# Order of the ScalarE steps for the last two heads at the end of the HGRN2 phase

A Trainium2 kernel in raw Bass, reviewed for correctness before it was run.

## The reference

~~~python
import jax, jax.numpy as jnp
from jax import lax
import numpy as np
D_MODEL = 2048
BATCH = 1
SEQ = 256
DEPTH = 2
DEC_BATCH = 1
DEC_SEQ = 32
PAST_LEN = 128
CHUNK = 64
SUB = 16
N_MIXERS = 2
N_HG_LAYERS = (DEPTH + 1) // 2
N_MLA_LAYERS = DEPTH // 2
HG_EXPAND = 128
HG_HEADS = D_MODEL // HG_EXPAND
HG_DK = HG_EXPAND
HG_DV = D_MODEL // HG_HEADS
HG_DIM = HG_HEADS * HG_DK
MLA_HEADS = 16
Q_LORA = 512
KV_LORA = 512
NOPE_DIM = 128
ROPE_DIM = 64
V_DIM = 128
ROPE_BASE = 10000.0
Q_BLOCK = 128
D_FF = 5632
CONV_K = 3
EPS = 1e-6
kernel_name = 'hybrid_hgrn2_mla_convffn_stream_step'
F32 = jnp.float32
def rms_norm(x, w):
    xf = x.astype(F32)
    y = xf * lax.rsqrt(jnp.mean(xf * xf, axis=-1, keepdims=True) + EPS)
    return (y * w.astype(F32)).astype(x.dtype)
def _gla_chunk(S, inp):
    q, k, v, logf = inp
    B, H, C, dk = q.shape
    ns = C // SUB
    b = jnp.cumsum(logf, axis=2)
    bs = b.reshape(B, H, ns, SUB, dk)
    qs = q.reshape(B, H, ns, SUB, dk)
    ks = k.reshape(B, H, ns, SUB, dk)
    vs = v.reshape(B, H, ns, SUB, -1)
    ref = jnp.concatenate([jnp.zeros_like(bs[:, :, :1, -1]), bs[:, :, :-1, -1]], axis=2)
    q_ref = qs * jnp.exp(bs - ref[:, :, :, None])
    blk = jnp.arange(ns)
    earlier = blk[None, :] < blk[:, None]
    expo = ref[:, :, :, None, None, :] - bs[:, :, None]
    k_ref = ks[:, :, None] * jnp.exp(jnp.where(earlier[:, :, None, None], expo, -jnp.inf))
    a_off = jnp.einsum('bhitk,bhijuk->bhitju', q_ref, k_ref)
    o = jnp.einsum('bhitju,bhjuv->bhitv', a_off, vs)
    pos = jnp.arange(SUB)
    causal = pos[None, :] <= pos[:, None]
    d_expo = bs[:, :, :, :, None, :] - bs[:, :, :, None, :, :]
    decay = jnp.exp(jnp.where(causal[:, :, None], d_expo, -jnp.inf))
    a_diag = jnp.einsum('bhitk,bhituk,bhiuk->bhitu', qs, decay, ks)
    o = o + jnp.einsum('bhitu,bhiuv->bhitv', a_diag, vs)
    o = o.reshape(B, H, C, -1) + jnp.einsum('bhck,bhkv->bhcv', q * jnp.exp(b), S)
    b_last = b[:, :, -1]
    S_new = jnp.exp(b_last)[..., None] * S + jnp.einsum(
        'bhck,bhcv->bhkv', k * jnp.exp(b_last[:, :, None] - b), v)
    return S_new, o
def hgrn2_recurrence(q, k, v, logf, S0):
    B, H, L, _ = q.shape
    n = -(-L // CHUNK)
    padw = ((0, 0), (0, 0), (0, n * CHUNK - L), (0, 0))
    q, k, v, logf = (jnp.pad(t, padw) for t in (q, k, v, logf))
    to_chunks = lambda t: jnp.moveaxis(t.reshape(B, H, n, CHUNK, t.shape[-1]), 2, 0)
    S, o = lax.scan(_gla_chunk, S0, (to_chunks(q), to_chunks(k), to_chunks(v), to_chunks(logf)))
    o = jnp.moveaxis(o, 0, 2).reshape(B, H, n * CHUNK, -1)[:, :, :L]
    return o, S
def hgrn2_mixer(h, S0, w_in, g_norm_w, w_out, lb):
    B, L, _ = h.shape
    q, f, i, g = jnp.split(h @ w_in, 4, axis=-1)
    heads = lambda t, d: t.reshape(B, L, HG_HEADS, d).transpose(0, 2, 1, 3).astype(F32)
    q = jax.nn.silu(heads(q, HG_DK))
    lb = lb.astype(F32).reshape(HG_HEADS, 1, HG_DK)
    fg = lb + (1.0 - lb) * jax.nn.sigmoid(heads(f, HG_DK))
    k = 1.0 - fg
    logf = jnp.log(fg)
    v = heads(i, HG_DV)
    o, S = hgrn2_recurrence(q, k, v, logf, S0.astype(F32))
    o = o.transpose(0, 2, 1, 3)
    o = rms_norm(o, g_norm_w) * jax.nn.silu(g.reshape(B, L, HG_HEADS, HG_DV).astype(F32))
    y = o.reshape(B, L, HG_HEADS * HG_DV).astype(h.dtype) @ w_out
    return y, S.astype(h.dtype)
def rope(x, pos):
    half = ROPE_DIM // 2
    inv = ROPE_BASE ** (-jnp.arange(half, dtype=F32) / half)
    ang = pos[:, None] * inv[None]
    shape = (ang.shape[0],) + (1,) * (x.ndim - 3) + (half,)
    cos = jnp.cos(ang).reshape(shape)
    sin = jnp.sin(ang).reshape(shape)
    xf = x.astype(F32)
    x1, x2 = xf[..., :half], xf[..., half:]
    return jnp.concatenate([x1 * cos - x2 * sin, x2 * cos + x1 * sin], axis=-1).astype(x.dtype)
def chunk_causal_attention(q_nope, q_pe, k_nope, k_pe, v, q_chunk, k_chunk):
    B, Lq, H, _ = q_nope.shape
    blk = Q_BLOCK if Lq % Q_BLOCK == 0 else Lq
    nb = Lq // blk
    scale = (NOPE_DIM + ROPE_DIM) ** -0.5
    def one_block(args):
        qn, qp, qc = args
        s = jnp.einsum('bqhd,bkhd->bhqk', qn, k_nope) + jnp.einsum('bqhr,bkr->bhqk', qp, k_pe)
        s = s.astype(F32) * scale
        s = jnp.where(k_chunk[None, :] <= qc[:, None], s, -jnp.inf)
        p = jax.nn.softmax(s, axis=-1).astype(v.dtype)
        return jnp.einsum('bhqk,bkhv->bqhv', p, v)
    split = lambda t: jnp.moveaxis(t.reshape((B, nb, blk) + t.shape[2:]), 1, 0)
    o = lax.map(one_block, (split(q_nope), split(q_pe), q_chunk.reshape(nb, blk)))
    return jnp.moveaxis(o, 0, 1).reshape(B, Lq, H, -1)
def mla_mixer(h, ckv_cache, kpe_cache, past, w_down, q_norm_w, kv_norm_w, w_uq, w_ukv, w_out):
    B, L, _ = h.shape
    qpos = past + jnp.arange(L)
    pos_f = qpos.astype(F32)
    down = h @ w_down
    c_q = rms_norm(down[..., :Q_LORA], q_norm_w)
    c_kv = rms_norm(down[..., Q_LORA:Q_LORA + KV_LORA], kv_norm_w)
    k_pe = rope(down[..., Q_LORA + KV_LORA:], pos_f)
    q = (c_q @ w_uq).reshape(B, L, MLA_HEADS, NOPE_DIM + ROPE_DIM)
    q_nope = q[..., :NOPE_DIM]
    q_pe = rope(q[..., NOPE_DIM:], pos_f)
    if ckv_cache is None:
        ckv_all, kpe_all = c_kv, k_pe
    else:
        ckv_all = jnp.concatenate([ckv_cache.astype(c_kv.dtype), c_kv], axis=1)
        kpe_all = jnp.concatenate([kpe_cache.astype(k_pe.dtype), k_pe], axis=1)
    Lk = ckv_all.shape[1]
    kv = (ckv_all @ w_ukv).reshape(B, Lk, MLA_HEADS, NOPE_DIM + V_DIM)
    k_nope, v = kv[..., :NOPE_DIM], kv[..., NOPE_DIM:]
    o = chunk_causal_attention(q_nope, q_pe, k_nope, kpe_all, v,
                               qpos // CHUNK, jnp.arange(Lk) // CHUNK)
    y = o.reshape(B, L, MLA_HEADS * V_DIM) @ w_out
    return y, c_kv, k_pe
def conv_ffn(h, buf, w_in, conv_w, conv_b, w_out):
    L = h.shape[1]
    u = h @ w_in
    ext = jnp.concatenate([buf.astype(u.dtype), u], axis=1)
    c = conv_b
    for j in range(CONV_K):
        c = c + conv_w[j] * ext[:, j:j + L]
    gate, up = jnp.split(c, 2, axis=-1)
    y = (jax.nn.silu(gate) * up) @ w_out
    return y, ext[:, L:]
def trunk(x, hg_states, ckv_caches, kpe_caches, conv_states, lower_bounds, norm_w,
          hgrn_w_in, hgrn_gnorm_w, hgrn_w_out, mla_w_down, mla_q_norm_w, mla_kv_norm_w,
          mla_w_uq, mla_w_ukv, mla_w_out, ffn_w_in, ffn_conv_w, ffn_conv_b, ffn_w_out):
    past = 0 if ckv_caches is None else ckv_caches.shape[2]
    new_hg, new_ckv, new_kpe, new_conv = [], [], [], []
    for layer in range(DEPTH):
        idx = layer // N_MIXERS
        h = rms_norm(x, norm_w[layer, 0])
        if layer % N_MIXERS == 0:
            m, s = hgrn2_mixer(h, hg_states[idx], hgrn_w_in[idx], hgrn_gnorm_w[idx],
                               hgrn_w_out[idx], lower_bounds[layer])
            new_hg.append(s)
        else:
            m, c, kp = mla_mixer(h,
                                 None if ckv_caches is None else ckv_caches[idx],
                                 None if kpe_caches is None else kpe_caches[idx],
                                 past, mla_w_down[idx], mla_q_norm_w[idx], mla_kv_norm_w[idx],
                                 mla_w_uq[idx], mla_w_ukv[idx], mla_w_out[idx])
            new_ckv.append(c)
            new_kpe.append(kp)
        x = x + rms_norm(m, norm_w[layer, 1])
        f, buf = conv_ffn(rms_norm(x, norm_w[layer, 2]), conv_states[layer], ffn_w_in[layer],
                          ffn_conv_w[layer], ffn_conv_b[layer], ffn_w_out[layer])
        new_conv.append(buf)
        x = x + rms_norm(f, norm_w[layer, 3])
    return x, jnp.stack(new_hg), jnp.stack(new_ckv), jnp.stack(new_kpe), jnp.stack(new_conv)
def setup_inputs(seed: int = 0) -> dict:
    key = jax.random.key(seed)
    ks = jax.random.split(key, 24)
    nrm = lambda k, shape, scale: jax.random.normal(k, shape, F32) * scale
    gain = lambda k, shape: 1.0 + 0.05 * jax.random.normal(k, shape, F32)
    return {
        'x_prompt': nrm(ks[0], (BATCH, SEQ, D_MODEL), 1.0),
        'x_sample': nrm(ks[1], (DEC_BATCH, DEC_SEQ, D_MODEL), 1.0),
        'state_hgrn': nrm(ks[2], (N_HG_LAYERS, DEC_BATCH, HG_HEADS, HG_DK, HG_DV), 0.5),
        'cache_ckv': nrm(ks[3], (N_MLA_LAYERS, DEC_BATCH, PAST_LEN, KV_LORA), 1.0),
        'cache_kpe': nrm(ks[4], (N_MLA_LAYERS, DEC_BATCH, PAST_LEN, ROPE_DIM), 1.0),
        'state_conv': nrm(ks[5], (DEPTH, DEC_BATCH, CONV_K - 1, 2 * D_FF), 1.0),
        'norm_w': gain(ks[6], (DEPTH, 4, D_MODEL)),
        'lb_logits': nrm(ks[7], (DEPTH + 1, HG_DIM), 0.1),
        'hgrn_w_in': nrm(ks[8], (N_HG_LAYERS, D_MODEL, 4 * HG_DIM), D_MODEL ** -0.5),
        'hgrn_gnorm_w': gain(ks[9], (N_HG_LAYERS, HG_DV)),
        'hgrn_w_out': nrm(ks[10], (N_HG_LAYERS, HG_HEADS * HG_DV, D_MODEL), (HG_HEADS * HG_DV) ** -0.5),
        'mla_w_down': nrm(ks[11], (N_MLA_LAYERS, D_MODEL, Q_LORA + KV_LORA + ROPE_DIM), D_MODEL ** -0.5),
        'mla_q_norm_w': gain(ks[12], (N_MLA_LAYERS, Q_LORA)),
        'mla_kv_norm_w': gain(ks[13], (N_MLA_LAYERS, KV_LORA)),
        'mla_w_uq': nrm(ks[14], (N_MLA_LAYERS, Q_LORA, MLA_HEADS * (NOPE_DIM + ROPE_DIM)), Q_LORA ** -0.5),
        'mla_w_ukv': nrm(ks[15], (N_MLA_LAYERS, KV_LORA, MLA_HEADS * (NOPE_DIM + V_DIM)), KV_LORA ** -0.5),
        'mla_w_out': nrm(ks[16], (N_MLA_LAYERS, MLA_HEADS * V_DIM, D_MODEL), (MLA_HEADS * V_DIM) ** -0.5),
        'ffn_w_in': nrm(ks[17], (DEPTH, D_MODEL, 2 * D_FF), D_MODEL ** -0.5),
        'ffn_conv_w': nrm(ks[18], (DEPTH, CONV_K, 2 * D_FF), CONV_K ** -0.5),
        'ffn_conv_b': nrm(ks[19], (DEPTH, 2 * D_FF), 0.02),
        'ffn_w_out': nrm(ks[20], (DEPTH, D_FF, D_MODEL), D_FF ** -0.5),
    }
def reference(x_prompt, x_sample, state_hgrn, cache_ckv, cache_kpe, state_conv, norm_w, lb_logits,
              hgrn_w_in, hgrn_gnorm_w, hgrn_w_out, mla_w_down, mla_q_norm_w, mla_kv_norm_w,
              mla_w_uq, mla_w_ukv, mla_w_out, ffn_w_in, ffn_conv_w, ffn_conv_b, ffn_w_out):
    lower_bounds = jnp.cumsum(jax.nn.softmax(lb_logits.astype(F32), axis=0), axis=0)
    bp = x_prompt.shape[0]
    hg0 = jnp.zeros((N_HG_LAYERS, bp, HG_HEADS, HG_DK, HG_DV), x_prompt.dtype)
    conv0 = jnp.zeros((DEPTH, bp, CONV_K - 1, 2 * D_FF), x_prompt.dtype)
    y_prompt, hg_p, ckv_p, kpe_p, conv_p = trunk(
        x_prompt, hg0, None, None, conv0, lower_bounds, norm_w,
        hgrn_w_in, hgrn_gnorm_w, hgrn_w_out, mla_w_down, mla_q_norm_w, mla_kv_norm_w,
        mla_w_uq, mla_w_ukv, mla_w_out, ffn_w_in, ffn_conv_w, ffn_conv_b, ffn_w_out)
    y_sample, hg_s, ckv_s, kpe_s, conv_s = trunk(
        x_sample, state_hgrn, cache_ckv, cache_kpe, state_conv, lower_bounds, norm_w,
        hgrn_w_in, hgrn_gnorm_w, hgrn_w_out, mla_w_down, mla_q_norm_w, mla_kv_norm_w,
        mla_w_uq, mla_w_ukv, mla_w_out, ffn_w_in, ffn_conv_w, ffn_conv_b, ffn_w_out)
    return (y_prompt, y_sample, hg_p, hg_s, ckv_p, ckv_s, kpe_p, kpe_s, conv_p, conv_s)
_drawn_inputs = setup_inputs
def setup_inputs(seed=0):
    import zlib
    import numpy as np
    out = dict(_drawn_inputs(seed))
    spreads = {}
    factors = {}
    for name, (base, spread) in spreads.items():
        noise = np.random.default_rng([zlib.crc32(name.encode()), seed]).standard_normal(out[name].shape)
        drawn = base * np.exp(spread * noise) if base else spread * noise
        out[name] = __import__('jax').numpy.asarray(drawn.astype(out[name].dtype))
    for name, factor in factors.items():
        out[name] = (out[name] * factor).astype(out[name].dtype)
    return out
~~~

## The kernel before

This version failed with a data race:

~~~text
RaceCondition: Single-core race (core 0)
READ(vtok) without proper synchronization with prior op WRITE(vtok) which is Activation instruction #624, but this READ is only synchronized with Activation instructions through #621.
Prior Instruction I-2462 : ACT Activation wait:S[h_v_turned]>=16 out=[dt.float32@vtok_set:[[384, 96], [1, 384]]] in=[dt.float32@bank4_set:[[512, 96], [1, 384]], 0, 1, 0] func=ActivationFunctionType.Copy  update:S[h_v_tok]++1
Current Instruction I-9221 :  PE Matmult out=[dt.float32@bank5_set:[[1536, 128], [1, 128]]] in=[dt.float32@vtok_set:[[384, 96], [1, 128]], dt.float32@ktok_set:[[512, 96], [1, 128]]] start_tensor_calc=True stop_tensor_calc=True tile_size=(128, 128) tile_position=(0, 0) 
~~~

Parts that the change does not touch are left out, as marked.

~~~python
import math
from contextlib import ExitStack
import concourse.bass as bass
from concourse import mybir
F32 = mybir.dt.float32
F32R = mybir.dt.float32r
U32 = mybir.dt.uint32
ALU = mybir.AluOpType
ACT = mybir.ActivationFunctionType
AX_X = mybir.AxisListType.X
P = 128
TP = 256
TS = 32
T = TP + TS
PAST = 128
TK = TP + PAST + TS
EPS = 1e-6
LEVELS = 7
RING = 4
UNITS = 8
LATENT = 4
EXP_LN_SET = 6
SILU_SET = 18
EXP_MAX = 2.0 ** 63
NEGATIVE = -1e30
def pieces(kt):
    return [(a, min(UNITS, kt - a)) for a in range(0, kt, UNITS)]
def trunk_program(nc, a):
    D = a["x"].shape[1] * P
    KT = D // P
    HEADS = KT
    FT = 2 * (a["w_fo"].shape[2] // P)
    HF = FT // 2
    PAIRS = HEADS // 2
    SCALE = float(P + 64) ** -0.5
    PK, PH = pieces(KT), pieces(HF)
# ... lines 37 to 51 left out
    CHUNKS = {name: chunks for name, _, chunks, _ in order}
    assert len(PK) == 2
    first4 = [(t, s, n) for s, n in PK for t in range(4)]
    FIRST = {name: first4 + CHUNKS[name][8:] for name in
             ("hgrn_in", "hgrn_out", "down", "mla_out", "ffn_in00", "ffn_in10")}
    FIRST["down"] = first4 + [(4, s, n) for s, n in PK] + [(t, s, n) for s, n in PK for t in range(5, 9)]
    DOWN = [8, 4, 5, 6, 7, 0, 1, 2, 3]
    NEXT = {order[n][0]: order[n + 1][0] for n in range(len(order) - 1)}
    TILES = {name: tiles for name, _, _, tiles in order}
# ... lines 61 to 77 left out
    with ExitStack() as ctx:
        def sb(name, shape, dt=F32):
            return ctx.enter_context(nc.sbuf_tensor(name, shape, dt))
        def sem(name):
            return ctx.enter_context(nc.semaphore(name))
        psum = [ctx.enter_context(nc.psum_tensor(f"bank{n}", [P, 512], F32)) for n in range(5)]
        scores3 = ctx.enter_context(nc.psum_tensor("bank5", [P, 3, 512], F32))
# ... lines 85 to 88 left out
        X = sb("X", [P, KT, T])
# ... lines 90 to 92 left out
        with ExitStack() as mixer:
            def sbm(name, shape, dt=F32):
                taken["mixer"] += 4 * math.prod(shape[1:])
                return mixer.enter_context(nc.sbuf_tensor(name, shape, dt))
# ... lines 97 to 104 left out
        EXT = T + 4
        with ExitStack() as ffn:
            def sbf(name, shape, dt=F32):
                taken["ffn"] += 4 * math.prod(shape[1:])
                return ffn.enter_context(nc.sbuf_tensor(name, shape, dt))
# ... lines 110 to 115 left out
        Y = sb("Y", [P, max(KT, 16), T])
# ... lines 117 to 140 left out
        LR, RSA, RSB = small[:, 0, :], small[:, 1, :], small[:, 2, :]
        H_HI = h_hi[:, 0:KT * T].rearrange("p (k t) -> p k t", t=T)
        H_LO = h_lo[:, 0:KT * T].rearrange("p (k t) -> p k t", t=T)
# ... lines 144 to 154 left out
        STAT = 5
        SUMS = KT.bit_length() - 1
        AHEAD = 3
        EARLY = [{}, {10: 4, 13: 5}, {10: 4, 13: 5}, {10: 4, 13: 5}]
        assert KT == 2 ** SUMS
        IN = "hgrn_in"
# ... lines 161 to 223 left out
                    if kk == a0.units - 1:
                        mm.then_inc(chunk_done, 1)
            for k in range(2, 8):
                gemm_chunk(pe, phase, 0, k, H_HI, H_LO, KT, (h_ready, KT * s) if k == 4 else None)
                if k == 6:
                    pe.wait_ge(x_summed, SUMS * (s + 1))
                    pe.matmul(psum[STAT][:, 0:T], ones[:], ssx[:], start=True, stop=True).then_inc(n_sum, 1)
        def gemm_late(pe, phase, part, hi, lo, done, counts):
            if part == 0:
                pe.wait_ge(evacuated, tile_number(phase, 0, 0))
            if part < 4:
                gemm_chunk(pe, phase, 0, part, hi, lo, KT)
            elif part < 8:
                ch = Chunk(phase, 0, part)
                pe.wait_ge(lo_done, ch.number + 1)
                if part == 4:
                    pe.wait_ge(done, counts[0])
                for kk in range(ch.start, KT - 2):
                    product(pe, psum[ch.tile][:, 0:T], ch, kk - ch.start, hi[:, kk, :], lo[:, kk, :], False, False)
            else:
                kk = KT - 2 + (part - 8)
                pe.wait_ge(done, counts[part - 7])
                for k in range(4, 8):
                    ch = Chunk(phase, 0, k)
                    mm = product(pe, psum[ch.tile][:, 0:T], ch, kk - ch.start, hi[:, kk, :], lo[:, kk, :], False, kk == KT - 1)
                    if kk == KT - 1:
                        mm.then_inc(chunk_done, 1)
        hg = ctx.enter_context(ExitStack())
        BL = 96
        NB = T // BL
        FINE, COARSE, SUBS = 8, 32, BL // 32
        EVEN, A0, B0, F0 = 0, 48, 48 + 192, 48 + 192 + 144
        OQ, AQ, BK, BQ, Z0, FK, FQ = 0, 48, 192, 288, 432, 480, 544
        assert NB * BL == T and TP % BL == 64 and TS == 32 and F0 + BL <= 512
        class HG:
            base = Y[:, :, :].rearrange("p k t -> p (k t)")
            Z = base[:, 0:LEVELS * T]
            W = 640
            ZB = Z[:, 0:NB * W].rearrange("p (b c) -> p b c", b=NB)
            o = LEVELS * T
            EX = base[:, o:o + 3 * T]
            SG = base[:, o + 3 * T:o + 6 * T]
            B = base[:, o + 6 * T:o + 7 * T]
            EB = base[:, o + 7 * T:o + 8 * T]
            EE = base[:, o + 8 * T:o + 9 * T]
        assert 16 * T >= (LEVELS + 9) * T and NB * HG.W <= LEVELS * T
        qk = row_tiles[:, 4:6, :].rearrange("p r t -> p (r t)")
        query = qk[:, 0:T].rearrange("p (b n) -> p b n", b=NB)
        key_a = qk[:, T:2 * T]
        att = lev[0:BL, 0, 0:T].rearrange("p (b t) -> p b t", b=NB)
        pair_mask = lev[:, 1, 0:BL // 2]
        on = yt[:, 0, :]
        o_sq = yt[:, 1, :]
        t1 = yt[:, 2, :]
        names = ["scaled", "exps", "clamped", "logs", "sigmoids", "fgates", "keys", "gates", "logf", "decays", "ends_exp", "diffs",
                 "diffs_exp", "odd_ready", "ke_ready", "pairs_ready", "v_turned", "v_tok", "k_turned", "k_tok", "levels_done",
                 "att_ready", "updates", "first_state", "second_state", "states", "zeroed", "o_raw", "o_squared", "o_summed", "o_logs", "o_rstd", "o_scaled",
                 "o_ready", "o_hi", "o_done", "s_loaded", "s_stored", "lb_ready"]
        S = {n: sem("h_" + n) for n in names}
        TR, SU, GS, OV = psum[4], psum[5], psum[6], psum[7]
        ENDS = [(0, BL), (BL, BL), (2 * BL, TP - 2 * BL), (TP, TS)]
        def halves(ap, m):
            v = ap.rearrange("p (b two m) -> p b two m", two=2, m=m)
            return v[:, :, 0, :], v[:, :, 1, :]
        def block_halves(ap, m):
            v = ap.rearrange("p b (s two m) -> p b s two m", two=2, m=m)
            return v[:, :, :, 0, :], v[:, :, :, 1, :]
        FINE_G = [(0, 0, 6), (1, 72, 4), (2, 120, 2)]
        COARSE_G = [(0, 0, 24), (1, 72, 16), (2, 120, 8)]
        def z_group(m, at, n):
            at += AQ if m == FINE else BQ
            return HG.ZB[:, :, at:at + (BL // m) * n].rearrange("p b (s m) -> p b s m", m=n)
        z_odd_q = HG.ZB[:, :, OQ:AQ]
        z_even_k = HG.ZB[:, :, Z0:FK].unsqueeze(3)
        z_coarse_k = HG.ZB[:, :, BK:BQ]
        def scope(ap, m):
            return ap.rearrange("p b (s m) -> p b s m", m=m)
        def far_parts(ap):
            return [(HG.ZB[:, 0:2, FQ:FQ + 64], ap[:, 0:2, 32:BL], 31), (HG.ZB[:, 0:2, FQ + 64:FQ + 96], ap[:, 0:2, 64:BL], 63),
                    (HG.ZB[:, 2:3, FQ:FQ + 32], ap[:, 2:3, 32:64], 31)]
        def far_keys(ap):
            return HG.ZB[:, :, FK:FQ].rearrange("p b (s m) -> p b s m", m=32), ap[:, :, 0:64].rearrange("p b (s m) -> p b s m", m=32)
        def by_block(ap):
            return ap.rearrange("p (b t) -> p b t", b=NB)
        def past_first(n):
            return not isinstance(n, int) or n > 0
        def values_out(act, r):
            act.wait_ge(chunk_done, last_chunk(IN, r, 2))
            if past_first(r):
                act.wait_ge(S["v_turned"], r)
            act.activation(vfm[:], psum[2][:, 0:T], ACT.Copy).then_inc(evacuated, 1)
        def gates_out(act, r):
            act.wait_ge(chunk_done, last_chunk(IN, r, 3))
            act.activation(graw[:], psum[3][:, 0:T], ACT.Copy).then_inc(evacuated, 1)
        def keys_by_token(act, t):
            act.wait_ge(S["k_turned"], t + 1)
            act.activation(ktok[0:BL, 0:2, :], TR[0:BL, 0:2 * P], ACT.Copy)
            act.activation(ktok[0:64, 2, :], TR[0:64, 2 * P:3 * P], ACT.Copy)
            act.activation(ktok[64:BL, 3, :], TR[64:BL, 2 * P:3 * P], ACT.Copy).then_inc(S["k_tok"], 1)
        def gate_exps(act, r):
            act.wait_ge(S["scaled"], 4 * r + 4)
            act.activation(HG.EX[:, 0:T], HG.EX[:, 0:T], ACT.Exp, scale=-1.0)
            act.activation(HG.EX[:, T:2 * T], qraw[:], ACT.Exp, scale=-1.0)
            act.activation(HG.EX[:, 2 * T:3 * T], graw[:], ACT.Exp, scale=-1.0).then_inc(S["exps"], 1)
        def sigmoids(act, r):
            act.wait_ge(S["clamped"], r + 1)
            act.activation(HG.SG, HG.EX, ACT.Ln, bias=1.0).then_inc(S["logs"], 1)
            act.wait_ge(S["logs"], r + 1)
            act.activation(HG.SG, HG.SG, ACT.Exp, scale=-1.0).then_inc(S["sigmoids"], 1)
        def decay_logs(act, r):
            act.wait_ge(S["fgates"], r + 1)
            act.activation(fgate[:], fgate[:], ACT.Ln).then_inc(S["logf"], 1)
        def out_squares(act, t):
            act.wait_ge(S["o_raw"], t + 1)
            act.activation(o_sq, OV[:, 0:T], ACT.Square).then_inc(S["o_squared"], 1)
        def states_out(act, t):
            act.wait_ge(S["states"], t + 1)
            for n, out in enumerate((a["o_hp"], a["o_hs"])):
                act.dma_start(out[bass.ds(t, 1), :, :].rearrange("h k v -> k (h v)"), s_new[:, n, :])\
                    .then_inc(S["s_stored"], 16)
            if not isinstance(t, int) or t < HEADS - 1:
                state_load(act, t + 1)
        def values_by_token(act, r):
            act.wait_ge(S["v_turned"], r + 1)
            act.activation(vtok[0:BL, :, :], TR[0:BL, 0:3 * P], ACT.Copy).then_inc(S["v_tok"], 1)
        def decay_exps(act, r):
            act.wait_ge(S["decays"], r + 1)
            if past_first(r):
                act.wait_ge(S["states"], r)
            act.activation(HG.EB, HG.B, ACT.Exp)
            for n, (b0, bn) in enumerate(ENDS):
                e = act.activation(HG.EE[:, b0:b0 + bn], HG.B[:, b0:b0 + bn], ACT.Exp, scale=-1.0,
                                   bias=HG.B[:, b0 + bn - 1:b0 + bn])
            e.then_inc(S["ends_exp"], 1)
        def diff_exps(act, r):
            act.wait_ge(S["diffs"], r + 1)
            act.activation(HG.ZB[:, 0:2, AQ:HG.W], HG.ZB[:, 0:2, AQ:HG.W], ACT.Exp)
            act.activation(HG.ZB[:, 2, AQ:FQ + 32], HG.ZB[:, 2, AQ:FQ + 32], ACT.Exp).then_inc(S["diffs_exp"], 1)
            act.wait_ge(S["diffs_exp"], r + 1)
            act.activation(z_odd_q, block_halves(query, 1)[1].rearrange("p b s m -> p b (s m)"), ACT.Copy)
            act.activation(halves(key_a, 1)[1], halves(key, 1)[1], ACT.Copy).then_inc(S["odd_ready"], 1)
        def out_root(act, t):
            act.wait_ge(S["o_summed"], t + 1)
            act.activation(LR, GS[:, 0:T], ACT.Ln, scale=1.0 / P, bias=eps[:, 0:1]).then_inc(S["o_logs"], 1)
            act.wait_ge(S["o_logs"], t + 1)
            act.activation(RSA, LR, ACT.Exp, scale=-0.5).then_inc(S["o_rstd"], 1)
        def out_top(act, t):
            act.wait_ge(S["o_ready"], t + 1)
            act.activation(o_hi[:, bass.ds(t, 1), :], on.unsqueeze(1), ACT.Copy).then_inc(S["o_hi"], 1)
        def hgrn_act(act, j, gemm, main, tail):
            r, t = j - 1, j - 2
            hi = lambda k: split_hi(act, IN, j, k)
            hi(0); hi(1)
            if main:
                values_out(act, r)
            hi(2); hi(3)
            if main:
                gates_out(act, r)
            if tail:
                keys_by_token(act, t)
            hi(4)
            if main:
                gate_exps(act, r)
                sigmoids(act, r)
            hi(5)
            if main:
                decay_logs(act, r)
            hi(6)
            if tail:
                out_squares(act, t)
                states_out(act, t)
            if main:
                values_by_token(act, r)
                decay_exps(act, r)
            hi(7)
            if main:
                diff_exps(act, r)
            if tail:
                out_root(act, t)
            if gemm:
                act.wait_ge(chunk_done, last_chunk(IN, j, 0))
                if main:
                    act.wait_ge(S["gates"], r + 1)
                act.activation(HG.EX[:, 0:T], psum[0][:, 0:T], ACT.Copy).then_inc(evacuated, 1)
                act.wait_ge(chunk_done, last_chunk(IN, j, 1))
                act.activation(qraw[:], psum[1][:, 0:T], ACT.Copy).then_inc(evacuated, 1)
            if tail:
                out_top(act, t)
        def hgrn_end_act(act):
            r, t = HEADS - 1, HEADS - 2
            hi = lambda k: split_hi(act, "hgrn_out", 0, k)
            hi(0); hi(1)
            values_out(act, r)
            hi(2); hi(3)
            gates_out(act, r)
            keys_by_token(act, t)
            gate_exps(act, r)
            sigmoids(act, r)
            hi(4)
            decay_logs(act, r)
            values_by_token(act, r)
            hi(5)
            decay_exps(act, r)
            states_out(act, t)
            diff_exps(act, r)
            out_squares(act, t)
            hi(6)
            out_root(act, t)
            keys_by_token(act, r)
            out_top(act, t)
            hi(7)
            out_squares(act, r)
            states_out(act, r)
            out_root(act, r)
            out_top(act, r)
        def scores_near(dve, t):
            dve.wait_ge(S["levels_done"], t + 1)
            dve.tensor_copy(att[0:32, :, 32:64], scores3[0:32, :, F0:F0 + 32])
            dve.tensor_copy(att[0:32, 0:2, 64:BL], scores3[0:32, 0:2, F0 + 32:F0 + 64])
            dve.tensor_copy(att[32:64, 0:2, 64:BL], scores3[32:64, 0:2, F0 + 64:F0 + 96])
            even, odd = (v.rearrange("p b s m -> p b (s m)") for v in block_halves(att, 1))
            ie = ident[0:BL, 0:BL].rearrange("p (s two) -> p s two", two=2)[:, :, 0].bitcast(U32)
            dve.drain()
            dve.copy_predicated(even, ie.unsqueeze(1).to_broadcast([BL, NB, BL // 2]), scores3[0:BL, :, EVEN:EVEN + 48])
            dve.drain()
            dve.copy_predicated(odd, pair_mask[0:BL, :].bitcast(U32).unsqueeze(1).to_broadcast([BL, NB, BL // 2]),
                                scores3[0:BL, :, A0:A0 + 48])
        def scores_far(dve, t):
            for m, groups, c0, lv in ((FINE, FINE_G, A0 + 48, 1), (COARSE, COARSE_G, B0, 3)):
                for g, at, n in (groups[1], groups[0], groups[2]):
                    level = lv + 1 if g == 1 else lv
                    mask = level_mask_f[0:BL, level, 0:BL // 2].bitcast(U32).rearrange("p (s c) -> p s c", c=m // 2)
                    mask = mask[:, :, (m // 4) * (g // 2) * 1:(m // 4) * (g // 2) + 1]
                    dve.drain()
                    z = dve.copy_predicated(scope(att, m)[:, :, :, m - n:m],
                                            mask.unsqueeze(1).to_broadcast([BL, NB, BL // m, n]),
                                            scores3[0:BL, :, c0 + at:c0 + at + (BL // m) * n]
                                            .rearrange("p b (s m) -> p b s m", m=n))
            z.then_inc(S["att_ready"], 1)
        def clamp(dve, r):
            dve.wait_ge(S["exps"], r + 1)
            dve.tensor_scalar(HG.EX, HG.EX, EXP_MAX, None, ALU.min).then_inc(S["clamped"], 1)
        def gates_keys_queries(dve, r):
            dve.wait_ge(S["sigmoids"], r + 1)
            dve.tensor_scalar(fgate[:], HG.SG[:, 0:T], oml[:, bass.ds(r, 1)], lb[:, bass.ds(r, 1)],
                              ALU.mult, ALU.add).then_inc(S["fgates"], 1)
            if past_first(r):
                dve.wait_ge(S["levels_done"], r)
            dve.scalar_tensor_tensor(out=key[:], in0=HG.SG[:, 0:T], scalar=oml[:, bass.ds(r, 1)],
                                     in1=HG.EX[:, 0:T], op0=ALU.mult, op1=ALU.mult)
            dve.tensor_tensor(query, by_block(qraw), by_block(HG.SG[:, T:2 * T]), ALU.mult)
        def new_states(dve, t, su=SU):
            dve.wait_ge(S["updates"], t + 1)
            if past_first(t):
                dve.wait_ge(S["s_stored"], 32 * t)
                dve.wait_ge(S["o_raw"], t)
            dve.wait_ge(S["s_loaded"], 16 * (t + 1))
            dve.tensor_copy(s_mid[:, 0, :], su[:, 0:P]).then_inc(S["first_state"], 1)
            dve.scalar_tensor_tensor(out=s_new[:, 1, :], in0=s_old[:], scalar=HG.EB[:, T - 1:T],
                                     in1=su[:, 3 * P:4 * P], op0=ALU.mult, op1=ALU.add)
            dve.wait_ge(S["first_state"], t + 1)
            dve.scalar_tensor_tensor(out=s_mid[:, 1, :], in0=s_mid[:, 0, :], scalar=HG.EB[:, 2 * BL - 1:2 * BL],
                                     in1=su[:, P:2 * P], op0=ALU.mult, op1=ALU.add).then_inc(S["second_state"], 1)
            dve.wait_ge(S["second_state"], t + 1)
            dve.scalar_tensor_tensor(out=s_new[:, 0, :], in0=s_mid[:, 1, :], scalar=HG.EB[:, TP - 1:TP],
                                     in1=su[:, 2 * P:3 * P], op0=ALU.mult, op1=ALU.add).then_inc(S["states"], 1)
        def decay_sums(dve, r):
            dve.wait_ge(S["logf"], r + 1)
            dve.tensor_tensor_scan(HG.B, carry[:], fgate[:], 0.0, ALU.mult, ALU.add).then_inc(S["decays"], 1)
        def differences(dve, r):
            dve.wait_ge(S["decays"], r + 1)
            bb = by_block(HG.B)
            bf, bs = block_halves(bb, 1)
            dve.tensor_tensor(z_even_k, bs, bf, ALU.subtract)
            for m, groups in ((FINE, FINE_G), (COARSE, COARSE_G)):
                for g, at, n in groups:
                    v = scope(bb, m)
                    ref = v[:, :, :, m - n - 1:m - n].to_broadcast([P, NB, BL // m, n])
                    dve.tensor_tensor(z_group(m, at, n), v[:, :, :, m - n:m], ref, ALU.subtract)
            v = scope(bb, FINE)
            ref = v[:, :, :, FINE - 1:FINE].to_broadcast([P, NB, BL // FINE, FINE])
            dve.tensor_tensor(scope(z_coarse_k, FINE), ref, v, ALU.subtract)
            zk, v = far_keys(bb)
            dve.tensor_tensor(zk, v[:, :, :, 31:32].to_broadcast([P, NB, 2, 32]), v, ALU.subtract)
            for zq, v, ref in far_parts(bb):
                n = 2 if zq.shape[1] == 2 else 1
                rb = bb[:, 0:2, ref:ref + 1] if n == 2 else bb[:, 2:3, ref:ref + 1]
                z = dve.tensor_tensor(zq, v, rb.to_broadcast([P, n, zq.shape[2]]), ALU.subtract)
            z.then_inc(S["diffs"], 1)
        def decayed(dve, r):
            dve.wait_ge(S["ends_exp"], r + 1)
            dve.tensor_tensor(by_block(qb), query, by_block(HG.EB), ALU.mult)
            dve.tensor_tensor(ke[:], key[:], HG.EE, ALU.mult).then_inc(S["ke_ready"], 1)
        def near_operands(dve, r):
            dve.wait_ge(S["diffs_exp"], r + 1)
            dve.tensor_tensor(block_halves(by_block(key_a), 1)[0], z_even_k, block_halves(by_block(key), 1)[0], ALU.mult)
            for m, groups in ((FINE, FINE_G), (COARSE, COARSE_G)):
                for g, at, n in groups:
                    z = z_group(m, at, n)
                    dve.tensor_tensor(z, z, scope(query, m)[:, :, :, m - n:m], ALU.mult)
            dve.tensor_tensor(z_coarse_k, z_coarse_k, by_block(key), ALU.mult)
        def far_operands(dve, r):
            zk, kb = far_keys(by_block(key))
            dve.tensor_tensor(zk, zk, kb, ALU.mult)
            for zq, v, _ in far_parts(query):
                z = dve.tensor_tensor(zq, zq, v, ALU.mult)
            z.then_inc(S["pairs_ready"], 1)
        def out_scaled(dve, t):
            dve.wait_ge(S["o_rstd"], t + 1)
            dve.scalar_tensor_tensor(out=t1, in0=gate[:], scalar=gnorm_w[:, 0:1], in1=RSA,
                                     op0=ALU.mult, op1=ALU.mult).then_inc(S["o_scaled"], 1)
            dve.wait_ge(S["o_scaled"], t + 1)
            dve.tensor_tensor(on, t1, OV[:, 0:T], ALU.mult).then_inc(S["o_ready"], 1)
        def silu_gate(dve, r):
            dve.tensor_tensor(gate[:], graw[:], HG.SG[:, 2 * T:3 * T], ALU.mult).then_inc(S["gates"], 1)
        def out_rest(dve, t):
            dve.wait_ge(S["o_hi"], t + 1)
            dve.tensor_tensor(o_lo[:, bass.ds(t, 1), :], on.unsqueeze(1), o_hi[:, bass.ds(t, 1), :].bitcast(F32),
                              ALU.subtract).then_inc(S["o_done"], 1)
        def hgrn_dve(dve, j, gemm, main, tail):
            r, t = j - 1, j - 2
            lo = lambda k: split_lo(dve, IN, j, k)
            lo(0); lo(1); lo(2); lo(3)
            if tail:
                scores_near(dve, t)
                scores_far(dve, t)
            lo(4)
            if main:
                clamp(dve, r)
                gates_keys_queries(dve, r)
            lo(5)
            if tail:
                new_states(dve, t)
            if main:
                decay_sums(dve, r)
            lo(6)
            if main:
                differences(dve, r)
            lo(7)
            if main:
                decayed(dve, r)
                near_operands(dve, r)
            if tail:
                out_scaled(dve, t)
            if main:
                silu_gate(dve, r)
                far_operands(dve, r)
            if tail:
                out_rest(dve, t)
        def hgrn_end_dve(dve):
            r, t = HEADS - 1, HEADS - 2
            lo = lambda k: split_lo(dve, "hgrn_out", 0, k)
            lo(0); lo(1); lo(2); lo(3)
            clamp(dve, r)
            scores_near(dve, t)
            gates_keys_queries(dve, r)
            scores_far(dve, t)
            decay_sums(dve, r)
            lo(4)
            new_states(dve, t)
            differences(dve, r)
            lo(5)
            decayed(dve, r)
            near_operands(dve, r)
            far_operands(dve, r)
            out_scaled(dve, t)
            silu_gate(dve, r)
            lo(6)
            new_states(dve, r, TR)
            out_rest(dve, t)
            scores_near(dve, r)
            scores_far(dve, r)
            lo(7)
            out_scaled(dve, r)
            out_rest(dve, r)
        def turn_values(pe, r):
            pe.wait_ge(S["scaled"], 4 * r + 3)
            if past_first(r):
                pe.wait_ge(S["k_tok"], r)
            for n in range(NB):
                tr = pe.transpose(TR[0:BL, n * P:(n + 1) * P], vfm[:, n * BL:(n + 1) * BL], ident[:])
            tr.then_inc(S["v_turned"], 1)
        def updates(pe, t, su=SU):
            for n in range(NB + 1):
                up = pe.matmul(su[:, n * P:(n + 1) * P], ktok[0:BL, n, :], vtok[0:BL, min(n, NB - 1), :], start=True, stop=True)
            up.then_inc(S["updates"], 1)
        def head_outputs(pe, t):
            pe.wait_ge(S["states"], t + 1)
            for n in range(NB):
                c = n * BL
                pe.matmul(OV[:, c:c + BL], vtok[0:BL, n, :], att[:, n, :], start=True, stop=(n == 0), skip_group_check=True)
                if n == 1:
                    pe.matmul(OV[:, c:c + BL], s_mid[:, 0, :], qb[:, c:c + BL], start=False, stop=True, skip_group_check=True)
                if n == 2:
                    pe.matmul(OV[:, c:TP], s_mid[:, 1, :], qb[:, c:TP], start=False, stop=False, skip_group_check=True)
                    ov = pe.matmul(OV[:, TP:T], s_old[:], qb[:, TP:T], start=False, stop=True, skip_group_check=True)
            ov.then_inc(S["o_raw"], 1)
        def square_sums(pe, t):
            pe.wait_ge(S["o_squared"], t + 1)
            pe.matmul(GS[:, 0:T], ones[:], o_sq, start=True, stop=True).then_inc(S["o_summed"], 1)
        def turn_keys(pe, r):
            pe.wait_ge(S["ke_ready"], r + 1)
            pe.wait_ge(S["v_tok"], r + 1)
            for n in range(NB):
                tr = pe.transpose(TR[0:BL, n * P:(n + 1) * P], ke[:, n * BL:(n + 1) * BL], ident[:])
            tr.then_inc(S["k_turned"], 1)
        def score_products(pe, r):
# ... lines 631 to 724 left out
        TRIPS = {name: trips for name, trips, _, _ in order}
# ... lines 726 to 793 left out
        SQ = [sq[:], LR]
# ... lines 795 to 818 left out
        NORM_OF = [IN, "ffn_in00", "down", "ffn_in10"]
# ... lines 820 to 885 left out
        NI = HF // 2
# ... lines 887 to 1017 left out
        CK_HI = h_hi[:, 0:LATENT * TK].rearrange("p (k t) -> p k t", t=TK)
        CK_LO = h_lo[:, 0:LATENT * TK].rearrange("p (k t) -> p k t", t=TK)
        CQ_HI = h_hi[:, LATENT * TK:LATENT * (T + TK)].rearrange("p (k t) -> p k t", t=T)
        CQ_LO = h_lo[:, LATENT * TK:LATENT * (T + TK)].rearrange("p (k t) -> p k t", t=T)
# ... lines 1022 to 1038 left out
        PR = TP + P + PAST + TS
# ... lines 1040 to 1046 left out
        SC = [psum[5], psum[7]]
        SS = [psum[6], psum[4]]
        LAST = slice(P - TS, P)
        SPANS = [(0, P), (P, TP)]
        PAIR = "pairs"
        KV, CQ = slice(LATENT, 2 * LATENT), slice(0, LATENT)
# ... lines 1053 to 1166 left out
        VT = (psum[0], psum[1])
# ... lines 1168 to 1536 left out
def kernel(x_prompt, x_sample, state_hgrn, cache_ckv, cache_kpe, state_conv, norm_w, lb_logits, hgrn_w_in, hgrn_gnorm_w,
# ... lines 1538 to 1543 left out
    D = x_prompt.shape[-1]
    KT = D // P
    H = D // P
    FF = ffn_w_out.shape[1]
    FT = FF // P
    HF = FT // 2
# ... lines 1550 to 1555 left out
    A = {}
# ... lines 1557 to 1610 left out
    for name, v in A.items():
        v = np.ascontiguousarray(v)
        arrays["in_" + name] = v
        args[name] = nc.dram_tensor("in_" + name, v.shape, mybir.dt.from_np(v.dtype), kind="ExternalInput").ap()
    for name, shape in outs.items():
        args[name] = nc.dram_tensor(name, shape, F32, kind="ExternalOutput").ap()
# ... lines 1617 to 1626 left out
~~~

## The change

The last head's values are copied from PSUM into the single `vtok` buffer, which the second-to-last head's state updates and outputs also read. The change issues `values_by_token(act, r)` after `out_squares(act, t)`, whose wait on `o_raw` shows that head `t` has finished with `vtok`. This gives the closing sequence the same rule as the steady loop, where the copy also follows `out_squares`. The arithmetic and the semaphore totals stay the same.

~~~diff
--- before.py
+++ after.py
@@ -420,14 +420,14 @@
             gate_exps(act, r)
             sigmoids(act, r)
             hi(4)
             decay_logs(act, r)
-            values_by_token(act, r)
             hi(5)
             decay_exps(act, r)
             states_out(act, t)
             diff_exps(act, r)
             out_squares(act, t)
+            values_by_token(act, r)
             hi(6)
             out_root(act, t)
             keys_by_token(act, r)
             out_top(act, t)
~~~

## The check

The check is the build for the chip, then a run in the instruction-level simulator with its race detector on. The run must end, and the outputs must be finite and agree with the reference within bounds. The ways it can end:

A. it passes
B. a data race: two accesses to the same memory (SBUF, PSUM or DRAM) that nothing orders, a PSUM bank conflict among them
C. a semaphore race: a wait that different increments can meet, or an increment or clear that is not ordered with a wait and can change what the wait sees
D. deadlock or hang: instructions wait on each other for ever, whether the build finds the cycle, the simulator stops, or the run times out
E. NaN or inf turns up in an output or on the way
F. wrong values: finite, but they differ from the reference by more than the check allows
G. a read of memory that was never written or still holds another tile's data, or an access out of bounds
H. the build refuses the kernel: no space, an operand or instruction that the hardware rules do not allow, or a check of the builder such as low-precision accumulation
I. the chip stops the program with an error

## The review, before the run

In the closing sequence r = 15 and t = 14.

**vtok, the reported race.** The writer is `act.activation(vtok[0:BL, :, :], TR[0:BL, 0:3 * P], ACT.Copy)`. The readers are `updates(pe, 14)` and `head_outputs(pe, 14)`. After the move, `out_squares(act, 14)` first executes `act.wait_ge(S["o_raw"], t + 1)`, that is 15. `o_raw` is incremented by the last matmul of `head_outputs(14)`, and TensorE completes in order, so every read of head 14's values is finished. This race is closed. Head 15's readers come after `turn_keys`, which waits `v_tok >= 16`.

**TR (bank 4).** `turn_values(15)` waits `k_tok >= 15`. `turn_keys(15)` waits `v_tok >= 16`, so the later copy still protects the bank. `keys_by_token(15)` waits `k_turned >= 16`. Safe.

**Counts.** `v_tok` still receives one increment per head, and no semaphore total changes.

**Deadlock.** `v_tok = 16` now depends on `diffs`, on `o_raw = 15` and on `hi(5)`. `turn_keys(15)` already needed `ke_ready = 16`, which comes after `hi(5)`, `states = 15` and `decay_exps(15)`. The new dependence is therefore only on `head_outputs(14)`. A cycle needs the hidden TensorE sequence to place `turn_keys(15)` before `head_outputs(14)`. The helpers are defined in the order turn_values, updates, head_outputs, square_sums, turn_keys, which suggests otherwise. `square_sums(14)` needs `o_squared`, which is still incremented before the moved line.

**qb.** `head_outputs(14)` reads `qb`, and `decayed(dve, 15)` overwrites it.
- `decayed` waits only `ends_exp >= 16`. That comes from `decay_exps(15)`, which waits `decays` and `states >= 15`.
- `states = 15` is the event that *starts* `head_outputs(14)`; it does not show that its reads have ended.
- In the steady loop `out_squares(t)` stands before `decay_exps(r)`, so `ends_exp` carries `o_raw`. In the closing sequence `decay_exps(act, r)` still stands before `out_squares(act, t)`.
- On VectorE, `new_states(14)` waits `o_raw >= 14`, one head too few.
- The only other link is `hi(5)`/`lo(5)`. The placement of the splits around `values_out` and `gates_out` fits a ring of four, so chunk 5 would wait for chunk 1 of `hgrn_out`. That helps only if TensorE issues chunk 1 after `head_outputs(14)`.
- The order on ScalarE (`hi(5)`, later `out_squares(t)`, then `hi(6)`) suggests chunk 1 fills the gap between `updates(14)` and `head_outputs(14)`. In that case nothing orders the read and the write.

**s_old.** `states_out(act, 14)` waits `states >= 15` and then calls `state_load(act, t + 1)`. That load refills the `s_old` which `head_outputs(14)` reads in `s_old[:], qb[:, TP:T]`. The steady loop has `out_squares` before it; the closing sequence does not. It is safe if the hidden `state_load` waits on `o_raw` itself, or if TensorE issues chunk 1 after `head_outputs(14)`.

**Score banks 5 to 7.** In the steady loop `out_scaled(t)` precedes `far_operands(r)`, so `pairs_ready` shows that `OV` has been read. In the closing sequence `far_operands` comes first. The hidden TensorE code then needs its own wait, for example on `o_ready`, before `score_products(15)`.

**Other buffers.**
- `HG.EB` is guarded by the `states` wait in `decay_exps`.
- `s_mid` is guarded by `o_raw >= 15` in `new_states(15)`.
- `ktok` is rewritten only after `turn_keys(15)`, which the helper order puts behind `updates(14)` on TensorE.
- `att` is rewritten for head 15 only after `out_scaled(14)`, whose wait chain includes `o_raw = 15`.

Shapes, dtypes and numerics are untouched.

**Least trusted.** The `qb` overwrite by `decayed(dve, r)` deserves the least trust, with the `s_old` reload next. The failed run stopped at `updates(14)`, before either place could be checked, and the move repairs only `vtok`. A TensorE order with `head_outputs(14)` ahead of chunk 1 would cover both.

Chances: A 0.34, B 0.55, C 0.01, D 0.06, E 0.01, F 0.02, G 0.005, H 0.004, I 0.001.

Forecast: B

## The result

The version failed with a data race.

~~~text
RaceCondition: Single-core race (core 0)
WRITE(s_old) without proper synchronization with prior op READ(s_old) which is PE instruction #3606, but this WRITE is only synchronized with PE instructions through #3576. The current op is SDMA packets on HWDGE queue of Activation (qActDynamicHW) engines 0,1,2,3,4,5,6,7,8,9,10,11,12,13,14,15 (#46 on engine 0).
Prior Instruction I-9256 :  PE Matmult out=[dt.float32@bank5_set+1280:[[1536, 128], [1, 32]]] in=[dt.float32@row_tiles_set+2560:[[2880, 128], [1, 32]], dt.float32@s_old_set:[[128, 128], [1, 128]]] start_tensor_calc=False stop_tensor_calc=True tile_size=(128, 128) tile_position=(0, 0)  update:S[h_o_raw]++1
Current Instruction I-2474 : ACT DMACopy out=[dt.float32@s_old_set:[[128, 128], [1, 128]]] in=[dt.float32@in_s_in_set+245760:[[128, 128], [1, 128]]] queue=qActDynamicHW mode=Copy oob_is_err=True cce_op=AluOpType.bypass single_packet=False ant_dge_precooked=True  update:S[h_s_loaded]+=16
~~~

## The repair

A later version passed the same check. Against the failing version:

~~~diff
--- before.py
+++ after.py
@@ -335,20 +335,18 @@
             act.activation(fgate[:], fgate[:], ACT.Ln).then_inc(S["logf"], 1)
         def out_squares(act, t):
             act.wait_ge(S["o_raw"], t + 1)
             act.activation(o_sq, OV[:, 0:T], ACT.Square).then_inc(S["o_squared"], 1)
         def states_out(act, t):
             act.wait_ge(S["states"], t + 1)
             for n, out in enumerate((a["o_hp"], a["o_hs"])):
                 act.dma_start(out[bass.ds(t, 1), :, :].rearrange("h k v -> k (h v)"), s_new[:, n, :])\
                     .then_inc(S["s_stored"], 16)
-            if not isinstance(t, int) or t < HEADS - 1:
-                state_load(act, t + 1)
         def values_by_token(act, r):
             act.wait_ge(S["v_turned"], r + 1)
             act.activation(vtok[0:BL, :, :], TR[0:BL, 0:3 * P], ACT.Copy).then_inc(S["v_tok"], 1)
         def decay_exps(act, r):
             act.wait_ge(S["decays"], r + 1)
             if past_first(r):
                 act.wait_ge(S["states"], r)
             act.activation(HG.EB, HG.B, ACT.Exp)
             for n, (b0, bn) in enumerate(ENDS):
@@ -386,18 +384,19 @@
                 gate_exps(act, r)
                 sigmoids(act, r)
             hi(5)
             if main:
                 decay_logs(act, r)
             hi(6)
             if tail:
                 out_squares(act, t)
                 states_out(act, t)
+                state_load(act, t + 1)
             if main:
                 values_by_token(act, r)
                 decay_exps(act, r)
             hi(7)
             if main:
                 diff_exps(act, r)
             if tail:
                 out_root(act, t)
             if gemm:
@@ -420,18 +419,19 @@
             gate_exps(act, r)
             sigmoids(act, r)
             hi(4)
             decay_logs(act, r)
             hi(5)
             decay_exps(act, r)
             states_out(act, t)
             diff_exps(act, r)
             out_squares(act, t)
+            state_load(act, r)
             values_by_token(act, r)
             hi(6)
             out_root(act, t)
             keys_by_token(act, r)
             out_top(act, t)
             hi(7)
             out_squares(act, r)
             states_out(act, r)
             out_root(act, r)
@@ -504,21 +504,23 @@
             ref = v[:, :, :, FINE - 1:FINE].to_broadcast([P, NB, BL // FINE, FINE])
             dve.tensor_tensor(scope(z_coarse_k, FINE), ref, v, ALU.subtract)
             zk, v = far_keys(bb)
             dve.tensor_tensor(zk, v[:, :, :, 31:32].to_broadcast([P, NB, 2, 32]), v, ALU.subtract)
             for zq, v, ref in far_parts(bb):
                 n = 2 if zq.shape[1] == 2 else 1
                 rb = bb[:, 0:2, ref:ref + 1] if n == 2 else bb[:, 2:3, ref:ref + 1]
                 z = dve.tensor_tensor(zq, v, rb.to_broadcast([P, n, zq.shape[2]]), ALU.subtract)
             z.then_inc(S["diffs"], 1)
-        def decayed(dve, r):
+        def decayed_queries(dve, r):
             dve.wait_ge(S["ends_exp"], r + 1)
             dve.tensor_tensor(by_block(qb), query, by_block(HG.EB), ALU.mult)
+        def decayed_keys(dve, r):
+            dve.wait_ge(S["ends_exp"], r + 1)
             dve.tensor_tensor(ke[:], key[:], HG.EE, ALU.mult).then_inc(S["ke_ready"], 1)
         def near_operands(dve, r):
             dve.wait_ge(S["diffs_exp"], r + 1)
             dve.tensor_tensor(block_halves(by_block(key_a), 1)[0], z_even_k, block_halves(by_block(key), 1)[0], ALU.mult)
             for m, groups in ((FINE, FINE_G), (COARSE, COARSE_G)):
                 for g, at, n in groups:
                     z = z_group(m, at, n)
                     dve.tensor_tensor(z, z, scope(query, m)[:, :, :, m - n:m], ALU.mult)
             dve.tensor_tensor(z_coarse_k, z_coarse_k, by_block(key), ALU.mult)
@@ -555,19 +557,20 @@
             if tail:
                 new_states(dve, t)
             if main:
                 decay_sums(dve, r)
             lo(6)
             if main:
                 differences(dve, r)
             lo(7)
             if main:
-                decayed(dve, r)
+                decayed_queries(dve, r)
+                decayed_keys(dve, r)
                 near_operands(dve, r)
             if tail:
                 out_scaled(dve, t)
             if main:
                 silu_gate(dve, r)
                 far_operands(dve, r)
             if tail:
                 out_rest(dve, t)
         def hgrn_end_dve(dve):
@@ -577,21 +580,23 @@
             clamp(dve, r)
             scores_near(dve, t)
             gates_keys_queries(dve, r)
             scores_far(dve, t)
             decay_sums(dve, r)
             lo(4)
             new_states(dve, t)
             differences(dve, r)
             lo(5)
-            decayed(dve, r)
+            decayed_keys(dve, r)
             near_operands(dve, r)
             far_operands(dve, r)
+            dve.wait_ge(S["o_raw"], t + 1)
+            decayed_queries(dve, r)
             out_scaled(dve, t)
             silu_gate(dve, r)
             lo(6)
             new_states(dve, r, TR)
             out_rest(dve, t)
             scores_near(dve, r)
             scores_far(dve, r)
             lo(7)
             out_scaled(dve, r)
~~~

## Which parts matter

Each of these was run through the same check:

- only the part of the repair at lines 344 to 345 (from `if not isinstance(t, int) or t < HEADS - 1:`) of the failing version: deadlocked ("DeadlockException: Deadlock detected! / simulate(): machine quiescent with 36 timeline(s) still parked — deadlock: /   core 0 I-1459: parked on SemWait { wait: SyncWait { sync_type: semaphore, id: 114, ant_name: Some("evacuated"), wait_mode: sem_ge_reg, wait_value: None, wait_reg: Some("Pool_tmp_1456") }, receive_overhead_ns: 35 }")
- only the part of the repair at lines 395 to 395 (from `if main:`) of the failing version: failed with a data race ("RaceCondition: Single-core race (core 0) / WRITE(s_old) without proper synchronization with prior op WRITE(s_old) that updates h_s_loaded to 32, but this WRITE only waited on h_s_loaded >= 16. Both are SDMA packets (numbered per (queue, engine) ring, over the whole run, in the order their producers registered them): prior is packets on HWDGE queue of Activation (qActDynamicHW) engines 0,1,2,3,4,5,6,7,8,9,10,11,12,13,14,15 (#4 on engine 0); current is packets on HWDGE queue of Activation (qActDynamicHW) engines 0,1,2,3,4,5,6,7,8,9,10,11,12,13,14,15 (#5 on")
- only the part of the repair at lines 429 to 429 (from `values_by_token(act, r)`) of the failing version: failed with a data race, as before
- the repair without its part at lines 344 to 345 (from `if not isinstance(t, int) or t < HEADS - 1:`) of the failing version: failed with a data race ("RaceCondition: Single-core race (core 0) / WRITE(s_old) without proper synchronization with prior op WRITE(s_old) that updates h_s_loaded to 32, but this WRITE only waited on h_s_loaded >= 16. Both are SDMA packets (numbered per (queue, engine) ring, over the whole run, in the order their producers registered them): prior is packets on HWDGE queue of Activation (qActDynamicHW) engines 0,1,2,3,4,5,6,7,8,9,10,11,12,13,14,15 (#4 on engine 0); current is packets on HWDGE queue of Activation (qActDynamicHW) engines 0,1,2,3,4,5,6,7,8,9,10,11,12,13,14,15 (#5 on")
- the repair without its part at lines 395 to 395 (from `if main:`) of the failing version: deadlocked ("DeadlockException: Deadlock detected! / simulate(): machine quiescent with 36 timeline(s) still parked — deadlock: /   core 0 I-1459: parked on SemWait { wait: SyncWait { sync_type: semaphore, id: 114, ant_name: Some("evacuated"), wait_mode: sem_ge_reg, wait_value: None, wait_reg: Some("Pool_tmp_1456") }, receive_overhead_ns: 35 }")
- the repair without its part at lines 429 to 429 (from `values_by_token(act, r)`) of the failing version: deadlocked ("DeadlockException: Deadlock detected! / simulate(): machine quiescent with 14 timeline(s) still parked — deadlock: /   core 0 I-1477: parked on SemWait { wait: SyncWait { sync_type: semaphore, id: 118, ant_name: Some("n_rstd"), wait_mode: sem_ge_imm, wait_value: Some(3), wait_reg: None }, receive_overhead_ns: 8 }")

## Why

**The fault.** In `hgrn_end_act`, t = 14 and r = 15, and ScalarE runs `decay_exps(act, r)`, `states_out(act, t)`, `diff_exps(act, r)`, `out_squares(act, t)` in that order. `states_out` waits only `act.wait_ge(S["states"], t + 1)`, that is 15. It stores the new states and then calls `state_load(act, t + 1)`, which refills the single `s_old`.

`states = 15` is also what `head_outputs(pe, 14)` waits for before it starts. Its last matmul reads the old state: `ov = pe.matmul(OV[:, TP:T], s_old[:], qb[:, TP:T], ...)`. So the event that releases the refill also releases the reader. The end of the read is marked by `o_raw`, and ScalarE first waits for that in `out_squares(14)`, two calls after the DMA was issued.

The message agrees. The DMA source `in_s_in_set+245760` is 15 × 128 × 128, head 15's state. The prior read writes `bank5_set+1280`, which is 1024 + 256: bank 7 (`OV`) at column TP. It carries `S[h_o_raw]++1`. ScalarE was ordered only through PE #3576, and the read is #3606.

In the steady loop `out_squares(act, t)` precedes `states_out(act, t)`, so the same helper is safe there. The moved line did not create the race. `states_out` stood before `out_squares` in the earlier version too, and the `vtok` race stopped that run first.

**The repair.** Three parts work together:
- Lines 344 to 345 take the load out of `states_out`.
- Line 395 puts it back in the steady loop, in the same place.
- Line 429 adds `state_load(act, r)` after `out_squares(act, t)`, so `o_raw >= 15` precedes the refill.

This is a cure: the issuing engine now waits for the reader's own completion.

The runs show that all three are needed.
- Any version that keeps the load in `states_out` and adds line 395 loads twice per tail trip. The write-write race names `h_s_loaded` 32 against a wait for 16, which fits t = 0.
- Line 429 alone leaves the early load in place, and the race remains.
- Without 429, `new_states(dve, r, TR)` on VectorE waits `s_loaded >= 256`. The load that should follow `out_squares(14)` on ScalarE is absent, so one first load and fourteen tail loads give 240.
- With the load removed and no line 395, `new_states` at t = 1 waits for 32, and no load after the first comes before it.

The printed deadlock lines name other semaphores (`evacuated`, `n_rstd`). That those waits stand behind the missing loads is inferred from the counts.

**The rest of the repair.** The split of `decayed`, with `dve.wait_ge(S["o_raw"], t + 1)` before `decayed_queries`, has nothing to do with `s_old`. By the code it orders the overwrite of `qb` after `head_outputs(14)` has read it. `ends_exp` carries `states >= 15` but not `o_raw >= 15`: this run shows ScalarE still unordered with that read after `decay_exps(15)`. No printed run isolates this part. That the three ScalarE parts alone would then meet a race on `qb` is likely, but not run.

The evidence does not settle what PE #3576 is, nor where `head_outputs(14)` stands among the GEMM chunks.

## On a chip

It could do harm: if the load lands before the last matmul of `head_outputs(14)` reads `s_old`, head 14's sample tokens get head 15's initial state, which is finite and raises no error. The tool found nothing that orders the two, and the Trainium skill's "DMA: Bandwidth & Descriptors" says DMA engines do not wait on semaphores, so only a wait on the issuing sequencer could hold the load back. How often the timing would lose is not shown.

## The review in hindsight

The review forecast B and was right. The step that decided it was to stop trusting `states`: it "is the event that *starts* `head_outputs(14)`; it does not show that its reads have ended." It then compared the closing order with the steady loop and noted of `s_old`: "The steady loop has `out_squares` before it; the closing sequence does not." That is the reported race, reader line included.

It ranked `qb` first and `s_old` second, while the tool stopped at `s_old`. That ranking is at most a small flaw, since the detector stops at the first race. For `s_old` the early wait and the refill stand in one helper on one engine, whereas the `qb` argument also ran through the splits on VectorE. The repair guards both buffers, which supports the `qb` suspicion without a run that proves it.

The remark that a TensorE order "with `head_outputs(14)` ahead of chunk 1 would cover both" left a way out. The run closes it for `s_old`: after `hi(5)`, ScalarE was ordered only through PE #3576.

The concern about banks 5 to 7 proved harmless. The passing version still runs `far_operands` before `out_scaled`.

## What to carry to other kernels

When a helper is called in a new order, as in a loop's closing sequence, list what the old order guaranteed and check that some wait still gives it. A semaphore that starts a reader cannot guard a refill of what that reader reads; look for one that rises only when its last read has completed. After mending one race, look at every other buffer the same reader uses, because the detector stops at the first. When a load is moved between call sites, count loads per trip: two raced here, and none left the waiters parked.
